# A change to a kernel

A Trainium2 kernel in raw Bass. Each change is traced through the code before it is run; then its result is given, and at the end why.

## The inputs

From the reference program:

~~~python
D_MODEL = 1024
BATCH = 1
SEQ = 512
DEPTH = 2
HEAD_DIM = 64
FOURIER_WIDTH = D_MODEL // 4
FOURIER_CH = HEAD_DIM
N_FOURIER_GROUPS = FOURIER_WIDTH // FOURIER_CH
ATTN_WIDTH = D_MODEL // 2
N_Q_HEADS = ATTN_WIDTH // HEAD_DIM
N_KV_HEADS = 2
KV_WIDTH = N_KV_HEADS * HEAD_DIM
MEM_WIDTH = D_MODEL // 4
N_MEM_HEADS = MEM_WIDTH // HEAD_DIM
N_MEM = 256
MIX_WIDTH = FOURIER_WIDTH + ATTN_WIDTH + MEM_WIDTH
IN_WIDTH = FOURIER_WIDTH + ATTN_WIDTH + 2 * KV_WIDTH + MEM_WIDTH
WINDOW = 128
BLOCK = 128
ROPE_THETA = 10000.0
D_FF = -(-8 * D_MODEL // (3 * 256)) * 256
EPS = 1e-6
NEG_INF = -1e30
D_FF_2 = 2816
NORM_EPS = 1e-6
LRU_WIDTH = 512
LRU_HEADS = 8
LRU_HEAD_DIM = LRU_WIDTH // LRU_HEADS
LRU_CONV_WIDTH = 4
LRU_C = 8.0
MLA_HEADS = 8
QK_NOPE_DIM = 64
QK_ROPE_DIM = 32
V_HEAD_DIM = 64
Q_LORA_RANK = 384
KV_LORA_RANK = 256
Q_BLOCK = 128
CONV_CH = 512
CONV_WIDTH = 31
N_BRANCH = 3
IN_A = 2 * LRU_WIDTH
IN_B = Q_LORA_RANK + KV_LORA_RANK + QK_ROPE_DIM
def setup_inputs(seed=0):
    out = dict(first_inputs(seed))
    for name, value in second_inputs(seed + 1).items():
        if name != "x":
            out[name + "_2"] = value
    return out
def setup_inputs(seed=0):
    import zlib
    import numpy as np
    out = dict(_drawn_inputs(seed))
    spreads = {}
    factors = {'sink': 8.0,
     'ffn1_norm_2': 8.0,
     'mix_norm_2': 4.463,
     'lru_conv_b_2': 2.886,
     'lru_b_gate_2': 25.369,
     'q_norm_2': 8.0,
     'kv_norm_2': 8.0,
     'conv_dw_b_2': 20.977,
     'conv_ln_g_2': 64.0,
     'conv_ln_b_2': 64.0,
     'conv_b_out_2': 47.665,
     'ffn2_norm_2': 8.0,
     'final_norm_2': 21.48,
     'b_in_2': 2.826}
    for name, (base, spread) in spreads.items():
        noise = np.random.default_rng([zlib.crc32(name.encode()), seed]).standard_normal(out[name].shape)
        drawn = base * np.exp(spread * noise) if base else spread * noise
        out[name] = __import__('jax').numpy.asarray(drawn.astype(out[name].dtype))
    for name, factor in factors.items():
        out[name] = (out[name] * factor).astype(out[name].dtype)
    return out
~~~

## The kernel

This version passes the check below. Parts that the changes do not touch are left out, as marked.

~~~python
from contextlib import ExitStack
import numpy as np
import concourse.bass as bass
from concourse import mybir
F32 = mybir.dt.float32
F32R = mybir.dt.float32r
I32 = mybir.dt.int32
ALU = mybir.AluOpType
ACT = mybir.ActivationFunctionType
P = 128
DEPTH = 2
SEQ = 512
# ... lines 13 to 18 left out
HEAD = 64
# ... lines 20 to 90 left out
    before = np.where(i[None, :] >= i[:, None], 0.0, MASKED)
# ... lines 92 to 110 left out
class Tally:
# ... lines 112 to 120 left out
    def one(self, name, by=1):
        self.n[name] = self.n.get(name, 0) + by
        return by
    def now(self, name):
        value = self.n.get(name, 0)
        if self.turn is not None and self.per_turn.get(name, 0):
            value = self.turn * self.per_turn[name] + value
        return value
    def next(self, name, by=1):
        self.one(name, by)
        return self.now(name)
    def turns(self, eng, first, end, per_turn, label):
        start = dict(self.n)
        eng.sem_inc(self.carrier, 1)
        with eng.Fori(first, end) as turn:
# ... lines 136 to 141 left out
            for name in set(self.n):
                made = self.n[name] - shifted.get(name, 0)
                if name in per_turn and made == 0:
                    self.n[name] = start.get(name, 0)
                    continue
                if made != per_turn.get(name, 0):
                    self.wrong.append((label, name, made, self.eng_name))
                self.n[name] = start.get(name, 0) + (end - first) * made
# ... lines 150 to 157 left out
SEVEN_AT = {key: n + 1 for n, key in enumerate(SEVEN_ORDER)}
N_PRODUCTS = len(SEVEN_ORDER)
COPY_AT = {key: n + 1 for n, key in enumerate(key for key in SEVEN_ORDER if key[1] not in ("P4", "P2"))}
# ... lines 161 to 171 left out
def two_blocks(nc, t, out):
# ... lines 173 to 210 left out
    mla_prob = [place(f"mla_prob{i}", [P, ROWS_4], at=at)
                for i, at in enumerate((W_LO + 4 * UNIT, W_HI + 4 * UNIT, BROADCASTS, BROADCASTS + 4 * ROWS_4))]
# ... lines 213 to 236 left out
    X_SUMS = {"B11": 1, "T3": 3, "T2": 5, "B12": 6, "T4": 7, "B21": 8, "T1": 9, "B22": 10}
    X_FORMS = {"B11": (seven_x[:, 0, :], seven_x[:, 1, :]), "T3": (seven_x[:, 2, :], seven_x[:, 3, :]),
               "T2": (seven_x[:, 4, :], seven_x[:, 5, :]), "T4": (seven_x[:, 6, :], seven_x[:, 7, :]),
               "B21": (late_hi[:, 0, :], seven_x[:, 8, :]), "T1": (late_hi[:, 1, :], seven_x[:, 9, :]),
               "B22": (late_hi[:, 2, :], seven_x[:, 10, :])}
# ... lines 242 to 263 left out
    def x_sum(name):
        return x_sums[:, X_SUMS[name], :]
# ... lines 266 to 361 left out
    with stack:
        G = [stack.enter_context(nc.psum_tensor(f"products{i}", [P, 2, SEQ], F32)) for i in range(2)]
        B4, B5, B6, B7 = (stack.enter_context(nc.psum_tensor(f"small{i}", [P, SEQ], F32)) for i in range(4))
        sems = {}
        def sem(name):
            sems[name] = stack.enter_context(nc.semaphore(name))
            return sems[name]
        raw_loaded = [sem("raw_loaded0"), sem("raw_loaded1")]
        hi_ready = sem("hi_ready")
        lo_ready = sem("lo_ready")
        piece_done = sem("piece_done")
        read_out = [sem("read_out0"), sem("read_out1")]
        consts_loaded, x_loaded, rows_zeroed = sem("consts_loaded"), sem("x_loaded"), sem("rows_zeroed")
        ident_loaded, x_rest_loaded = sem("ident_loaded"), sem("x_rest_loaded")
        rows_loaded, pos_loaded, turned = sem("rows_loaded"), sem("pos_loaded"), sem("turned")
        turn_copied, angle, table = sem("turn_copied"), sem("angle"), sem("table")
        xt_copied = sem("xt_copied")
        soft_in, soft_exp, setup_done = sem("soft_in"), sem("soft_exp"), sem("setup_done")
        sin_done = sem("sin_done")
        x_ready = sem("x_ready")
        src_ready = sem("src_ready")
        ah_ready, al_ready = sem("ah_ready"), sem("al_ready")
        sq_ready, sq_used = sem("sq_ready"), sem("sq_used")
        totals_ready = sem("totals_ready")
        sum_ready = sem("sum_ready")
        pow_asked, pow_done = sem("pow_asked"), sem("pow_done")
        diag_ready, spread_read = sem("diag_ready"), sem("spread_read")
# ... lines 389 to 395 stand in the diff
        tok_done, stat_ready, y_scaled, z_ready = (sem(n) for n in ("tok_done", "stat_ready", "y_scaled", "z_ready"))
        mem_loaded, c1_loaded, wf_zeroed, wf_loaded, dft_loaded = (
            sem(n) for n in ("mem_loaded", "c1_loaded", "wf_zeroed", "wf_loaded", "dft_loaded"))
        rot_ready, rot_used, rope_ready = sem("rot_ready"), sem("rot_used"), sem("rope_ready")
        swap_ready, swap_copied = sem("swap_ready"), sem("swap_copied")
        even_read, pe_copied = sem("even_read"), sem("pe_copied")
        four_ready, four_copied = sem("four_ready"), sem("four_copied")
        row_read, chunks_read = sem("row_read"), sem("chunks_read")
        s_ready, m_ready, e_ready, p_ready = (sem(n) for n in ("s_ready", "m_ready", "e_ready", "p_ready"))
        t_ready, pt_ready, o_ready, o_used = (sem(n) for n in ("t_ready", "pt_ready", "o_ready", "o_used"))
        fill_done, fill_read = sem("fill_done"), sem("fill_read")
        gate_zeroed, gate_loaded = sem("gate_zeroed"), sem("gate_loaded")
        branch_ready = sem("branch_ready")
        bias_done, xa_ready = sem("bias_done"), sem("xa_ready")
        gates_ready, sig_ready, e2_ready, v_ready = (sem(n) for n in ("gates_ready", "sig_ready", "e2_ready", "v_ready"))
        conv_done, mean_ready, centred, ln_ready = (sem(n) for n in ("conv_done", "mean_ready", "centred", "ln_ready"))
        gate_ready, merged_ready = sem("gate_ready"), sem("merged_ready")
        gain_loaded, tok_copied, x_added = sem("gain_loaded"), sem("tok_copied"), sem("x_added")
        final_ready, stored = sem("final_ready"), sem("stored")
        Tally.carrier = sem("wait_carrier")
        row_loads = row_copies(t, rows, columns)
        n_setup_loads = 3
        block = stack.enter_context(nc.Block())
        def col(name, l, c, last=P):
            first, step = columns[name]
# ... lines 421 to 482 left out
        def _(sp):
# ... lines 484 to 518 left out
            def by_tokens(w, l, halves):
                for half, units in enumerate(halves):
# ... lines 521 to 582 left out
        def _(pe):
# ... lines 584 to 589 left out
            def piece(blocks, first=True, last=True, n=SEQ, fresh=None, hooks=None, signals=True, into=0, ends=False,
# ... lines 591 to 595 left out
                order = [(b, k) for b, (_, terms) in enumerate(blocks) for k in range(len(terms))]
                if fresh or tell or pairs is not None:
                    order.sort(key=lambda at: at[1])
                for b, k in order:
# ... lines 600 to 607 left out
                    for q, (w, x) in enumerate(((w_hi, hi), (w_hi, lo), (w_lo, hi))):
# ... lines 609 to 613 left out
                if signals:
# ... lines 615 to 623 left out
            def by_tokens(hi, lo, halves, before, last_stage=False):
                p = c.group % 2
                scaled = c.now("y_scaled")
                for half, (banks, units) in enumerate(zip(token_banks(p), halves)):
                    if half and last_stage:
                        pe.wait_ge(tok_copied, 2 * TC)
                    for u, chunks in enumerate(units):
# ... lines 631 to 637 left out
                        for n, t in order:
# ... lines 639 to 641 left out
                            for q, (x, w) in enumerate(((hi, w_hi), (lo, w_hi), (hi, w_lo))):
# ... lines 643 to 673 left out
            def sum_groups(totals, columns=B7[:]):
                pe.wait_ge(totals_ready, c.next("totals_ready"))
                for g, total in enumerate(totals):
# ... lines 677 to 687 left out
            def seven():
                at = {name: c.now(name) for name in SEVEN_TOTALS}
                halves = c.now("half_lo")
                first_unit, first_group = c.unit, c.group
                for v, name in SEVEN_ORDER:
                    slot, pair = (first_unit + v) % 2, (first_group + v) % 2
                    if name == "P1":
                        w, x, out, starts = "A11", "B11", z_bank(pair), True
# ... lines 696 to 700 left out
                    elif name == "P7":
                        w, x, out, starts = "S3", "T3", y_bank(pair), True
# ... lines 703 to 705 left out
                    elif name == "P6":
                        w, x, out, starts = "S2", "T2", z_bank(pair), False
                        pe.wait_ge(part_copied, at["part_copied"] + COPY_AT[v, "P1"])
                    elif name == "P4":
                        w, x, out, starts = "A22", "T4", y_bank(pair), False
# ... lines 711 to 717 left out
                    elif name == "P5":
                        w, x, out, starts = "S1", "T1", z_bank(pair), False
                        pe.wait_ge(form_lo, at["form_lo"] + 3 * v + 3)
                        pe.wait_ge(part_copied, at["part_copied"] + COPY_AT[v, "P6"])
                    else:
                        w, x, out, starts = "S4", "B22", z_bank(pair), False
                        pe.wait_ge(part_copied, at["part_copied"] + COPY_AT[v, "P5"])
                    if v == 0:
                        pe.wait_ge(half_lo, halves + ("P1", "P7", "P6", "P4", "P2", "P5", "P3").index(name) + 1)
                    (wh, wl), (xh, xl) = w_form(w, v, slot), X_FORMS[x]
                    for k in range(4):
                        cut, part = slice(k * P, (k + 1) * P), slice(k * HALF, (k + 1) * HALF)
                        for q, (ww, xx) in enumerate(((wh, xh), (wh, xl), (wl, xh))):
# ... lines 731 to 737 left out
                c.one("half_lo", 7)
# ... lines 739 to 871 left out
            for l in range(DEPTH):
# ... lines 873 to 905 left out
                def during_queries():
# ... lines 907 to 911 left out
                    for j in range(2):
                        for i, name in enumerate(("dft_cos", "dft_sin")):
# ... lines 914 to 931 left out
                def fill_tile(hi, lo, b, part, parts=2, n=SEQ):
# ... lines 933 to 939 left out
                    for k in range(part * DC // parts, (part + 1) * DC // parts):
                        for q, (w, x) in enumerate(((w_hi, hi), (w_hi, lo), (w_lo, hi))):
# ... lines 942 to 1062 left out
            for l in range(DEPTH):
# ... lines 1064 to 1100 left out
                def heads_piece(blocks, copied=False):
# ... lines 1102 to 1105 left out
                    for b, terms in enumerate(blocks):
                        for k, (still, moving) in enumerate(terms):
                            for q, (i, j) in enumerate(((0, 0), (0, 1), (1, 0))):
# ... lines 1109 to 1191 left out
                for _ in c.turns(pe, 0, 2, PER_TURN["w_out"], "w_out"):
                    for j in range(2):
                        take_unit()
                        piece([(P, [(k * 2 * P + b * P, mg_hi[:, k, :], mg_lo[:, k, :]) for k in range(last)])
                               for b in range(2)], last=False, signals=False)
# ... lines 1197 to 1201 left out
        def _(act):
            c = Tally("scalar")
            c.n.update(read_out0=1, read_out1=1, sq_used=1)
            def split_hi(loads=2):
# ... lines 1206 to 1208 left out
                act.activation(w_hi[:, s, :], raw[:, s, :], ACT.Copy).then_inc(hi_ready, 1)
# ... lines 1210 to 1235 left out
            def highs_of_x(gain, l, fresh=True):
                for i in range(DC):
# ... lines 1238 to 1240 left out
                    act.activation(a_hi[:, i, :], xT[:, i, :], ACT.Copy, scale=col(gain, l, i)).then_inc(ah_ready, 1)
            def operand_and_squares(gain, l):
                split_hi()
                for i in range(DC):
                    act.wait_ge(x_ready, c.next("x_ready"))
                    c.apart(act)
                    act.activation(a_hi[:, i, :], xT[:, i, :], ACT.Copy, scale=col(gain, l, i)).then_inc(ah_ready, 1)
                    act.activation(entry_squares[:, i, :], xT[:, i, :], ACT.Square).then_inc(sq_ready, 1)
                    c.one("sq_used")
            def squares_of_x():
                for i in range(DC):
                    if i >= 3:
                        act.wait_ge(sq_used, c.now("sq_used") - 2)
                    act.activation(X[:, (0, 2, 3)[i % 3], :], xT[:, i, :], ACT.Square).then_inc(sq_ready, 1)
                    c.one("sq_used")
            def high_and_square(chunks, gain):
                group_read()
                c.apart(act)
                for i in chunks if gain else ():
                    c.apart(act)
                    act.activation(a_hi[:, i, :], xT[:, i, :], ACT.Copy, scale=col(*gain, i)).then_inc(ah_ready, 1)
                for i in chunks:
                    if i >= 3:
                        act.wait_ge(sq_used, c.now("sq_used") - 2)
                    act.activation(X[:, (0, 2, 3)[i % 3], :], xT[:, i, :], ACT.Square).then_inc(sq_ready, 1)
# ... lines 1266 to 1273 stand in the diff
                    s = c.split % 2
                    c.split += 1
                    act.wait_ge(raw_loaded[s], c.next(f"raw_loaded{s}", 32))
                    if v >= 2:
                        act.wait_ge(seven_done, at["seven_done"] + SEVEN_AT[v - 2, "P2"])
                    whole = raw[:, s, :].rearrange("p (k b n) -> p k b n", b=2, n=P)[:, :, 0, :]
                    act.activation(quads_of(w_forms("AA", v, s)[0]), whole, ACT.Copy).then_inc(form_hi, 1)
                def high_sums(name, v, n):
                    act.wait_ge(sums_ready, at["sums_ready"] + 2 * v + n)
                    s = (c.split - 1) % 2
                    act.activation(w_forms(name, v, s)[0], w_pair_sum(name, v, s), ACT.Copy).then_inc(form_hi, 1)
                def high_a22(v):
                    s = (c.split - 1) % 2
                    if v >= 2:
                        act.wait_ge(seven_done, at["seven_done"] + SEVEN_AT[v - 1, "P4"])
                    act.activation(quads_of(w_form("A22", v, s)[0]), quarter(s, A22), ACT.Copy).then_inc(form_hi, 1)
                def copied(v, name, dst, src):
                    act.wait_ge(seven_done, at["seven_done"] + SEVEN_AT[v, name])
                    act.activation(dst, src, ACT.Copy).then_inc(part_copied, 1)
                def high_of_h(p):
                    act.wait_ge(h_ready, at["h_ready"] + p + 1)
                    act.wait_ge(seven_done, at["seven_done"] + SEVEN_AT[N_SEVEN - 1, LAST_USE[p]])
                    act.activation(h_hi[:, 2 * p:2 * p + 2, :], h_full[:, 2 * p:2 * p + 2, :], ACT.Copy).then_inc(hh_ready, 1)
                for i in range(N_PLAIN):
                    if i == 0:
                        unit_done()
                    else:
                        act.wait_ge(piece_done, c.next("piece_done"))
                        high_aa(0)
                    group_read()
# ... lines 1304 to 1312 stand in the diff
                        high_a22(0)
                        act.wait_ge(piece_done, c.next("piece_done"))
                        half_high("B21")
                        half_high("T1")
                    group_skipped()
                first = c.group
                for v in range(N_SEVEN + 2):
                    pair = (first + v) % 2
                    last = v == N_SEVEN - 1
                    if v == N_SEVEN:
                        for p in (0, 1, 2):
                            high_of_h(p)
                    if 1 <= v <= N_SEVEN:
                        copied(v - 1, "P5", out_quarter(v - 1, 1, 1), z_bank(1 - pair))
                    if v < N_SEVEN - 1:
                        high_aa(v + 1)
                    elif last:
                        act.wait_ge(seven_done, at["seven_done"] + SEVEN_AT[v - 1, "P2"])
                        split_hi()
                    if v < N_SEVEN:
                        if v and v % 2 == 0:
                            act.wait_ge(h_ready, at["h_ready"] + max(N_PLAIN, v // 2))
                        copied(v, "P1", out_quarter(v, 0, 0), z_bank(pair))
                    if v == 0:
                        copied(v, "P7", p7_tile(v), y_bank(pair))
                        half_high("B22")
# ... lines 1339 to 1386 left out
            def by_tokens(halves):
                for half, (banks, units) in enumerate(zip(token_banks(c.group % 2), halves)):
# ... lines 1389 to 1399 left out
            def last_tokens():
                act.dma_start(final_gain[:], t["final_norm_2"].partition_broadcast(P)).then_inc(gain_loaded, 16)
                for half, units in enumerate(FF_UNITS):
                    for u in range(len(units) - 1):
# ... lines 1404 to 1406 left out
                        for m in {1: range(4), 3: range(4, 2 * TC)}.get(u, ()) if not half else ():
                            act.wait_ge(turned, n_param_tiles + DC + 1 + m)
                            act.activation(out_tok[:, m // 2, m % 2 * SEQ:(m % 2 + 1) * SEQ], (B4, B5, B6, B7)[m % 4][:],
                                           ACT.Copy).then_inc(tok_copied, 1)
# ... lines 1411 to 1420 left out
            def latent_attention(leave):
                def exponentials(i, rows):
                    for r in rows if i < MLA_HEADS else ():
# ... lines 1424 to 1426 left out
                        e = act.activation(tile, tile, ACT.Exp, bias=stats[:, 3, at:at + 1], scale=QK ** -0.5,
# ... lines 1428 to 1430 left out
                def turned(half, n):
                    act.wait_ge(t_ready, c.next("t_ready"))
                    act.activation(mla_turned[half][:, 0:n], mla_turn_bank(2 * pair + half)[:, 0:n], ACT.Copy).then_inc(pt_ready, 1)
# ... lines 1434 to 1474 left out
            for i in range(n_param_tiles):
                act.wait_ge(turned, DC + i + 1)
                act.activation(params[:, i * P:(i + 1) * P], (B4, B5)[i % 2][:, 0:P], ACT.Copy).then_inc(turn_copied, 1)
            split_hi()
            for l in range(DEPTH):
# ... lines 1480 to 1489 left out
                for i in range(DC // 2):
                    act.wait_ge(swap_ready, c.next("swap_ready"))
                    act.activation(memT[:, 2 * i:2 * i + 2, :], B6[:], ACT.Copy).then_inc(swap_copied, 1)
                act.wait_ge(swap_copied, c.next("swap_copied", DC // 2))
                c.apart(act)
                for i in range(DC):
                    act.activation(m_hi[:, i, :], memT[:, i, :], ACT.Copy, scale=col("g_mem", l, i)).then_inc(ah_ready, 1)
# ... lines 1497 to 1500 left out
                act.activation(v_tok[:], B6[:], ACT.Copy).then_inc(swap_copied, 1)
                act.wait_ge(four_ready, c.next("four_ready"))
                act.activation(mf[:], B6[:], ACT.Copy).then_inc(four_copied, 1)
# ... lines 1504 to 1507 left out
                def fourier_copy():
# ... lines 1509 to 1513 left out
                    act.activation(dst, src, ACT.Copy).then_inc(four_copied, 1)
                    c.fouriers += 1
                def turn_copy(n):
                    act.wait_ge(t_ready, c.next("t_ready"))
                    act.activation(turned_quad(n), turn_bank(n), ACT.Copy).then_inc(pt_ready, 1)
                def exponentials_of(i):
# ... lines 1520 to 1524 left out
                    for r in range(4):
                        tile, s = prob_rows(i)[:, r, 0:qd["n"]], at + place_of(r)
                        e = act.activation(tile, tile, ACT.Exp, bias=stats[:, 3, s:s + 1], scale=HEAD ** -0.5,
# ... lines 1528 to 1530 left out
                for i in range(len(quads) + 1):
# ... lines 1532 to 1534 left out
                    if i == 6:
                        act.wait_ge(swap_ready, c.next("swap_ready"))
                        act.activation(vm_tok[:], fill_bank, ACT.Copy).then_inc(swap_copied, 1)
# ... lines 1538 to 1561 left out
                for n, i in enumerate(mix_order):
# ... lines 1563 to 1567 left out
                    act.activation(a_hi[:, i, :], X[:, 2 + n % 2, :], ACT.Copy).then_inc(ah_ready, 1)
# ... lines 1569 to 1579 left out
            for l in range(DEPTH):
# ... lines 1581 to 1597 left out
                for i in range(LC):
                    for j, name in enumerate(("b_r", "b_i")):
# ... lines 1600 to 1604 left out
                def lru_powers(i):
# ... lines 1606 to 1609 left out
                    act.activation(lru_tanh[i % 2], sig[:, i, 0, :], ACT.Tanh, scale=once)
                    act.activation(lru_square[i % 2], sig[:, i, 0, :], ACT.Exp, scale=twice)
                    act.activation(sig[:, i, 0, :], sig[:, i, 0, :], ACT.Exp, scale=once).then_inc(e2_ready, 1)
                def high_of_lru(i):
                    act.wait_ge(v_ready, c.next("v_ready"))
                    act.activation(ya_hi[:, i, :], gelu[:, i, :], ACT.Copy).then_inc(ah_ready, 1)
# ... lines 1616 to 1624 left out
                for i in range(LC):
                    act.activation(sig[:, i, 1, :], sig[:, i, 1, :], ACT.Sqrt, scale=-1.0).then_inc(root_done, 1)
# ... lines 1627 to 1656 left out
                for i in sum(RANKS, ()):
                    act.wait_ge(src_ready, c.next("src_ready"))
                    act.activation(a_hi[:, i, :], craw[:, i, :], ACT.Copy).then_inc(ah_ready, 1)
# ... lines 1660 to 1663 left out
                def even_heads(tile, first):
# ... lines 1665 to 1667 left out
                    act.activation(tile[0:HEAD, first:first + 4:2, :], G[p][0:HEAD, :, :], ACT.Copy).then_inc(even_read, 1)
                def whole_piece(dst, blocks, done=None):
# ... lines 1670 to 1672 left out
                    copied = act.activation(dst, G[p][:, 0:blocks, :], ACT.Copy)
# ... lines 1674 to 1685 left out
                def leave():
                    i = next(pair)
                    act.wait_ge(o_ready, c.next("o_ready"))
                    act.activation(yb_hi[:, i, :], mla_out[i % 2], ACT.Copy).then_inc(ah_ready, 1)
                    for chunk in LEFT_CHUNKS[i]:
                        act.activation(a_hi[:, chunk, :], xT[:, chunk, :], ACT.Copy,
                                       scale=col("mix_norm", l, chunk)).then_inc(ah_ready, 1)
# ... lines 1693 to 1712 left out
                def merged(j, half):
# ... lines 1714 to 1716 left out
                    act.activation(mg_hi[:, 2 * j:2 * j + 2, :], X[:, 2 * half:2 * half + 2, :], ACT.Copy).then_inc(ah_ready, 1)
                for j in range(0, DC // 2, 2):
                    for half in range(2):
                        unit_done()
                        gate(2 * half, (2 * (j + half) + 2 * DC, 2 * (j + half) + 1 + 2 * DC))
                        if j == 0 and half == 0:
                            for i in range(LC):
                                act.wait_ge(ln_ready, c.next("ln_ready"))
                                c.apart(act)
                                act.activation(conv[:, i, :], conv[:, i, :], ACT.Silu, bias=col("ln_b", l, i),
                                               scale=col("ln_g", l, i)).then_inc(act_step, c.one("act_step"))
                                act.wait_ge(act_step, c.now("act_step"))
                                act.activation(yc_hi[:, i, :], conv[:, i, :], ACT.Copy).then_inc(ah_ready, 1)
# ... lines 1730 to 1740 left out
        def _(dve):
            c = Tally("vector")
            def settled():
                dve.wait_ge(dve_step, c.now("dve_step"))
            def stepped(ins):
                ins.then_inc(dve_step, c.one("dve_step"))
            def split_lo(loads=2):
# ... lines 1748 to 1751 left out
                dve.tensor_tensor(w_lo[:, s, :], raw[:, s, :], w_hi[:, s, :].bitcast(F32), ALU.subtract).then_inc(lo_ready, 1)
# ... lines 1753 to 1793 left out
            def lows_of_x(i, gain, l):
                dve.wait_ge(ah_ready, c.next("ah_ready"))
                dve.scalar_tensor_tensor(a_lo[:, i, :], xT[:, i, :], col(gain, l, i), a_hi[:, i, :].bitcast(F32),
                                         ALU.mult, ALU.subtract).then_inc(al_ready, c.one("al_ready"))
# ... lines 1798 to 1811 left out
            def low_of(dst, full, hi, signal):
                dve.wait_ge(ah_ready, c.next("ah_ready"))
                dve.tensor_tensor(dst, full, hi.bitcast(F32), ALU.subtract).then_inc(sems[signal], 1)
            def group_totals(groups, squares, signals=True):
# ... lines 1816 to 1818 left out
                for group in groups:
                    for i in group[1:]:
                        total = dve.tensor_tensor(squares[group[0]], squares[group[0]], squares[i], ALU.add)
                        if i == chunks[-1] and signals:
# ... lines 1823 to 1826 left out
            def group_means(groups, columns=B7[:], sums=1):
                dve.wait_ge(sum_ready, c.next("sum_ready", sums))
                for g, group in enumerate(groups):
# ... lines 1830 to 1832 left out
            def group_diagonals(groups, squares):
                dve.wait_ge(pow_done, c.next("pow_done"))
                for g, group in enumerate(groups):
# ... lines 1836 to 1866 left out
            def by_tokens(halves, gain, l, next_gain):
                p = c.group % 2
                first, second = token_banks(p)
                for half, units in enumerate(halves):
# ... lines 1871 to 1899 left out
            def last_tokens(scale):
                first, second = token_banks(c.group % 2)
                def add(i, half):
                    dst = out_tok[:, i, half * SEQ:(half + 1) * SEQ]
                    dve.scalar_tensor_tensor(dst, (first, second)[half][i], scale, dst, ALU.mult, ALU.add).then_inc(
# ... lines 1905 to 1913 left out
                        dve.scalar_tensor_tensor(out_tok[:, i, channels], out_tok[:, i, channels], mean_sq[:, i:i + 1],
                                                 final_gain[:, channels], ALU.mult, ALU.mult).then_inc(final_ready, 1)
                for half, units in enumerate(FF_UNITS):
                    for u in range(len(units) - 1):
                        piece()
                        if not half or u < len(units) - 2:
                            split_lo()
                        if half and u == 0:
                            dve.wait_ge(stat_ready, c.next("stat_ready", TC))
                            stepped(dve.tensor_scalar(stats[:, 2, 0:TC], stats[:, 0, 0:TC], 1.0 / D, EPS, ALU.mult, ALU.add))
                    if not half:
                        dve.wait_ge(tok_done, c.next("tok_done", TC))
                        split_lo()
                        dve.wait_ge(tok_copied, 2 * TC)
                        for i in range(TC):
                            add(i, 0)
                settled()
                dve.wait_ge(gain_loaded, 16)
                for i in range(TC):
                    dve.wait_ge(tok_done, c.next("tok_done"))
                    add(i, 1)
                    dve.wait_ge(x_added, c.now("x_added"))
                    if i:
                        apply(i - 1)
                    root(i)
# ... lines 1939 to 1954 stand in the diff
                    dve.tensor_tensor(lo, x_sum(name), hi.bitcast(F32), ALU.subtract).then_inc(half_lo, c.one("half_lo"))
                def first_sums(v):
                    s = c.split % 2
                    c.split += 1
                    dve.wait_ge(raw_loaded[s], c.next(f"raw_loaded{s}", 32))
                    if v >= 2:
                        dve.wait_ge(seven_done, at["seven_done"] + SEVEN_AT[v - 2, "P6"])
                    s3, s2 = (quads_of(w_sum(name, v, s)) for name in ("S3", "S2"))
                    stepped(dve.tensor_tensor(s3, quarter(s, A11), quarter(s, A21), ALU.subtract))
                    settled()
                    dve.tensor_tensor(s2, quarter(s, A22), s3, ALU.subtract).then_inc(sums_ready, 1)
                def other_sums(v):
                    s = (c.split - 1) % 2
                    if v >= 2:
                        dve.wait_ge(seven_done, at["seven_done"] + SEVEN_AT[v - 2, "P3"])
                    s2, s4, s1 = (quads_of(w_sum(name, v, s)) for name in ("S2", "S4", "S1"))
                    dve.wait_ge(sums_ready, at["sums_ready"] + 2 * v + 1)
                    stepped(dve.tensor_tensor(s4, quarter(s, A12), s2, ALU.subtract))
                    dve.tensor_tensor(s1, quarter(s, A21), quarter(s, A22), ALU.add).then_inc(sums_ready, 1)
                def low_aa(v):
                    s = (c.split - 1) % 2
                    hi, lo = w_forms("AA", v, s)
                    whole = raw[:, s, :].rearrange("p (k b n) -> p k b n", b=2, n=P)[:, :, 0, :]
                    dve.wait_ge(form_hi, at["form_hi"] + 4 * v + 1)
                    if v >= 2:
                        dve.wait_ge(seven_done, at["seven_done"] + SEVEN_AT[v - 2, "P2"])
                    dve.tensor_tensor(quads_of(lo), whole, quads_of(hi).bitcast(F32), ALU.subtract).then_inc(form_lo, 1)
                def low_sums(name, v, n):
# ... lines 1983 to 1987 left out
                    dve.tensor_tensor(lo, w_pair_sum(name, v, s), hi.bitcast(F32), ALU.subtract).then_inc(form_lo, 1)
                def low_a22(v):
# ... lines 1990 to 1994 left out
                    dve.tensor_tensor(quads_of(lo), quarter(s, A22), quads_of(hi).bitcast(F32), ALU.subtract).then_inc(lo_ready, 1)
                def with_p7(v):
                    dve.wait_ge(part_copied, at["part_copied"] + COPY_AT[v, "P5"])
                    out = out_quarter(v, 1, 1)
                    dve.tensor_tensor(out, out, p7_tile(v), ALU.add).then_inc(c22_ready, 1)
                def with_p4(v, pair):
                    dve.wait_ge(part_copied, at["part_copied"] + COPY_AT[v, "P6"])
                    dve.wait_ge(seven_done, at["seven_done"] + SEVEN_AT[v, "P4"])
                    out = out_quarter(v, 1, 0)
                    dve.tensor_tensor(out, out, y_bank(pair), ALU.add).then_inc(c21_ready, 1)
                def with_p2(v, pair):
                    dve.wait_ge(seven_done, at["seven_done"] + SEVEN_AT[v, "P2"])
                    out = out_quarter(v, 0, 0)
                    dve.tensor_tensor(out, out, w_bank(pair), ALU.add).then_inc(c11_ready, 1)
                def gated(v):
                    dve.wait_ge(silu_ready, at["silu_ready"] + N_PLAIN + v // 2 + 1)
                    dve.wait_ge(part_copied, at["part_copied"] + COPY_AT[v, "P3"])
                    for ready in (c11_ready, c21_ready, c22_ready):
                        dve.wait_ge(ready, at[ready.name] + v + 1)
                    dve.tensor_tensor(up_tiles(v), up_tiles(v), gate_tiles(v), ALU.mult).then_inc(h_ready, 1)
                def low_of_h(p):
                    dve.wait_ge(hh_ready, c.next("hh_ready"))
                    two = slice(2 * p, 2 * p + 2)
                    dve.tensor_tensor(h_lo[:, two, :], h_full[:, two, :], h_hi[:, two, :].bitcast(F32),
# ... lines 2019 to 2032 stand in the diff
                        low_aa(0)
                        low_sums("SS", 0, 2)
                        low_sums("S1S4", 0, 3)
                        low_a22(0)
                    piece()
                    p = group()
                    scaled(X[:, 2:4, :], p, rs)
                    dve.wait_ge(silu_ready, at["silu_ready"] + i + 1)
                    dve.wait_ge(read_out[p], c.now(f"read_out{p}"))
# ... lines 2042 to 2057 stand in the diff
                for v in range(N_SEVEN):
                    pair = (first + v) % 2
                    last = v == N_SEVEN - 1
                    if last:
                        split_lo()
                    else:
                        first_sums(v + 1)
                    if v:
                        with_p7(v - 1)
                    if not last:
                        low_aa(v + 1)
                    if v == 0:
                        half_low("B22")
                    elif v % 2 == 0:
                        gated(v - 1)
                    if not last:
                        other_sums(v + 1)
                        low_sums("SS", v + 1, 2)
                    else:
                        low_of_h(0)
                    with_p4(v, pair)
                    if not last:
                        low_sums("S1S4", v + 1, 3)
                        low_a22(v + 1)
                    else:
# ... lines 2083 to 2093 left out
            def ffn(gain, l, post, scale, between=None, early=False, next_gain=None, squares=True, last=False):
# ... lines 2095 to 2102 left out
                if last:
                    last_tokens(scale)
# ... lines 2105 to 2107 left out
                for i in range(2):
                    for j in range(2):
# ... lines 2110 to 2120 left out
                        taken(dve.scalar_tensor_tensor(x2, G[p][:], scale, x2, ALU.mult, ALU.add), p)
# ... lines 2122 to 2124 left out
            def latent_attention(leave, beside, first_other, rest_of_other):
# ... lines 2126 to 2139 left out
                def scale(h):
# ... lines 2141 to 2153 left out
                scale(0)
                maxima(2, row_order)
                scale(1)
                rest_of_other()
                for pair in range(MLA_HEADS // 2):
# ... lines 2159 to 2164 left out
                    scale(2 * pair + 2)
# ... lines 2166 to 2171 left out
                    scale(a)
# ... lines 2173 to 2257 left out
            for l in range(DEPTH):
# ... lines 2259 to 2275 left out
                for i in range(DC):
                    dve.wait_ge(ah_ready, c.next("ah_ready"))
                    dve.scalar_tensor_tensor(m_lo[:, i, :], memT[:, i, :], col("g_mem", l, i), m_hi[:, i, :].bitcast(F32),
                                             ALU.mult, ALU.subtract).then_inc(al_ready, c.one("al_ready"))
# ... lines 2280 to 2323 left out
                def fill_evict(n):
# ... lines 2325 to 2330 left out
                    if n < 2:
# ... lines 2332 to 2334 left out
                        stepped(dve.tensor_tensor(folded[:, n, SEQ // 2:SEQ], early, late_half, ALU.subtract))
# ... lines 2336 to 2341 left out
                def maxima_of(i):
# ... lines 2343 to 2356 left out
                    if qd["sink"] is None:
                        negated = dve.tensor_scalar(stats[:, 3, four], stats[:, 0, four], -HEAD ** -0.5, None, ALU.mult)
                    else:
# ... lines 2360 to 2363 left out
                        negated = dve.tensor_tensor(stats[:, 2, four], stats[:, 3, four], below, ALU.subtract)
                    negated.then_inc(m_ready, 1)
# ... lines 2366 to 2672 left out
                            merged_ready, c.one("merged_ready"))
                        dve.wait_ge(merged_ready, c.now("merged_ready"))
                        low_of(mg_lo[:, two, :], gates, mg_hi[:, two, :], "hl_ready")
                        c.one("hl_ready")
                dve.wait_ge(hl_ready, c.now("hl_ready"))
                begin_sum()
                for j in range(4):
                    piece()
                    p = group()
                    x2 = xT[:, 2 * j:2 * j + 2, :]
                    taken(dve.tensor_tensor(x2, x2, G[p][:], ALU.add), p)
                    split_lo()
                    dve.wait_ge(read_out[p], c.now(f"read_out{p}"))
                    low_and_square((2 * j, 2 * j + 1), ("ffn2_norm", l))
                ffn("ffn2_norm", l, None, 0.5, early=True, next_gain=("ffn1_norm", l + 1) if l + 1 < DEPTH else None,
                    last=l + 1 == DEPTH)
        @block.gpsimd
        def _(pool):
            c = Tally("gpsimd")
            def token_roots():
                for i in range(TC):
                    pool.wait_ge(pow_asked, c.next("pow_asked"))
                    root = mean_sq[:, i:i + 1]
                    pool.tensor_tensor(root, root, minus_half[:, i:i + 1], ALU.pow).then_inc(pow_done, 1)
            def inverse_roots(*counts):
# ... lines 2698 to 2703 stand in the diff
            pool.wait_ge(x_loaded, 16)
            pool.wait_ge(x_rest_loaded, 16)
            for l in range(DEPTH):
                pool.wait_ge(x_ready, c.next("x_ready", DC))
                c.apart(pool)
                pool.dma_start(mem_tok[:], t["mem"].rearrange("o (t p) d -> p (o t) d", p=P)).then_inc(mem_loaded, 16)
                inverse_roots(TC)
                for name, tile in c1.items():
                    at, n = CONSTS[name]
                    pool.dma_start(tile[:], t["consts"][:, at:at + n]).then_inc(c1_loaded, 16)
                pool.memset(wf[:], 0.0).then_inc(wf_zeroed, 1)
                pool.wait_ge(wf_zeroed, c.next("wf_zeroed"))
                c.apart(pool)
                for half in range(2):
                    pool.dma_start(wf[half * HEAD:(half + 1) * HEAD, :, half * HEAD:(half + 1) * HEAD],
                                   t["w_fourier"][bass.ds(l, 1), half::2].rearrange("o j c e -> c (o j) e")).then_inc(wf_loaded, 16)
                inverse_roots(MEM // P)
                pool.wait_ge(fill_done, c.next("fill_done", 4))
                c.apart(pool)
                pool.dma_start(dft[:], t["dft"].rearrange("(t p) i n -> p t i n", p=P)).then_inc(dft_loaded, 16)
                c.one("fill_done", 4)
                c.one("x_ready", DC)
# ... lines 2726 to 2735 stand in the diff
                pool.wait_ge(gate_zeroed, c.next("gate_zeroed"))
                c.apart(pool)
                for half in range(2):
                    for i in range(2):
                        pool.dma_start(
                            gate_w[half * HEAD:(half + 1) * HEAD, :, i, half * HEAD:(half + 1) * HEAD],
                            t["lru_w_gate_2"][bass.ds(l, 1), half::2, :, i * HEAD:(i + 1) * HEAD].rearrange("o j c e -> c (o j) e"),
# ... lines 2743 to 2748 stand in the diff
def row_copies(t, rows, columns):
    whole = {"g_pre_mix": "g_pre_mix", "g_mem": "g_mem", "g_grp": "g_grp", "g_post_mix": "g_post_mix",
             "g_pre_ffn": "g_pre_ffn", "g_post_ffn": "g_post_ffn", "ffn1_norm": "ffn1_norm_2",
             "mix_norm": "mix_norm_2", "conv4_b": "lru_conv_b_2", "lambda": "lru_lambda_2", "q_norm": "q_norm_2",
             "kv_norm": "kv_norm_2", "dw_b": "conv_dw_b_2", "ln_g": "conv_ln_g_2", "ln_b": "conv_ln_b_2",
             "conv_b_out": "conv_b_out_2", "ffn2_norm": "ffn2_norm_2"}
    biases = {"b_a": 0, "b_b": IN_B, "b_c": IN_C, "b_g": IN_G}
    counts = dict(PARAM_ROWS, dw_w=CONV_TAPS * LC)
    out = []
    for name, n in counts.items():
        first, step = columns[name]
        if name != "dw_w":
            dst = rows[first % P:first % P + DEPTH * n, first // P, :]
        if name in whole:
            out.append((dst, t[whole[name]].rearrange("l (c p) -> (l c) p", p=P)))
            continue
        if name == "conv4_w":
            out.append((dst, t["lru_conv_w_2"].rearrange("l k (c p) -> (l k c) p", p=P)))
            continue
        if name == "final_norm":
            out.append((dst, t["final_norm_2"].rearrange("(c p) -> c p", p=P)))
            continue
        for l in range(DEPTH):
            at = first + l * step
# ... lines 2773 to 2808 left out
~~~

## The check

Each version is built for the chip and then run in the instruction-level simulator with its race detector on. The run must end, and the outputs must be finite and agree with the reference within bounds. A version can fail by a data race, a semaphore race, a deadlock, NaN or inf, wrong values, a read of memory that it has not written, or a refusal by the build. The simulator fills memory that was never written with NaN and refuses most reads of bytes that still belong to an earlier tile. The race detector takes semaphore waits and drains, with what follows from them, as order. Queue order serves between TensorE's matmuls and transposes, except in the row-tile case below; on another engine it does not order a compute instruction's write after an earlier compute instruction's read, whatever the distance. It also counts as data races, when nothing orders them, two engines on one PSUM bank and 32-partition quadrant, reads included; two matmuls from different row tiles of one tiling mode into one bank and quadrant; and two Pool instructions in which different Q7 cores both read or both write the same 16 partitions, the cores being counted from each operand's start partition. A wait on an engine's compute instruction covers its earlier compute instructions. Most reads of SBUF or PSUM bytes last written under another tensor's name are refused, padding included.

## Change 1, to the kernel above

~~~diff
--- before.py
+++ after.py
@@ -389,7 +389,9 @@
         root_asked, root_done = sem("root_asked"), sem("root_done")
         dve_step, act_step, pool_step = sem("dve_step"), sem("act_step"), sem("pool_step")
         silu_ready, h_ready, hh_ready, hl_ready = (sem(n) for n in ("silu_ready", "h_ready", "hh_ready", "hl_ready"))
-        half_ready, half_hi, half_lo = sem("half_ready"), sem("half_hi"), sem("half_lo")
+        half_hi, half_lo = sem("half_hi"), sem("half_lo")
+        quarters_ready, negated, t4_ready = sem("quarters_ready"), sem("negated"), sem("t4_ready")
+        t_landed = {name: sem("landed_" + name) for name in ("T3", "T1", "T2")}
         seven_done, part_copied = sem("seven_done"), sem("part_copied")
         sums_ready, form_hi, form_lo = sem("sums_ready"), sem("form_hi"), sem("form_lo")
         c11_ready, c21_ready, c22_ready = sem("c11_ready"), sem("c21_ready"), sem("c22_ready")
@@ -1266,8 +1268,12 @@
                     c.one("sq_used")
             def seven():
                 at = {name: c.now(name) for name in SEVEN_TOTALS}
-                halves = c.now("half_ready")
-                c.one("half_ready", 4)
+                def begin_sums():
+                    act.wait_ge(quarters_ready, c.next("quarters_ready"))
+                    act.activation(x_sum("T3"), x_sum("B12"), ACT.Copy, scale=-1.0).then_inc(negated, 1)
+                    act.activation(x_sum("T1"), x_sum("B11"), ACT.Copy, scale=-1.0).then_inc(negated, 1)
+                    act.activation(x_sum("T2"), x_sum("B11"), ACT.Copy).then_inc(negated, 1)
+                    c.one("quarters_ready")
                 def half_high(name):
                     act.activation(X_FORMS[name][0], x_sum(name), ACT.Copy).then_inc(half_hi, 1)
                 def high_aa(v):
@@ -1304,9 +1310,14 @@
                     act.activation(X[:, 0:2, :], X[:, 0:2, :], ACT.Silu).then_inc(silu_ready, 1)
                     if i == 0:
                         unit_done()
-                        for n, name in enumerate(("B11", "T3", "T2", "T4")):
-                            act.wait_ge(half_ready, halves + n + 1)
+                        begin_sums()
+                        half_high("B11")
+                        for name in ("T3", "T2"):
+                            act.wait_ge(t_landed[name], c.next("landed_" + name, 16))
                             half_high(name)
+                        act.wait_ge(t_landed["T1"], c.next("landed_T1", 16))
+                        act.wait_ge(t4_ready, c.next("t4_ready"))
+                        half_high("T4")
                     else:
                         high_sums("SS", 0, 1)
                         high_sums("S1S4", 0, 2)
@@ -1939,16 +1950,14 @@
                 apply(TC - 1)
             def seven(gain, l):
                 at = {name: c.now(name) for name in SEVEN_TOTALS}
-                def halves(first, slots, signals):
+                def halves(first, slots):
                     for k in range(4):
                         out = x_sums[:, slots[0]:slots[1] + 1:slots[1] - slots[0], k * HALF:(k + 1) * HALF]
                         made = dve.scalar_tensor_tensor(out, xT[:, first + k, :].rearrange("p (h n) -> p h n", h=2),
                                                         col(gain, l, first + k), rs[:].rearrange("p (h n) -> p h n", h=2),
                                                         ALU.mult, ALU.mult)
-                        if signals and k == 3:
-                            made.then_inc(half_ready, c.one("half_ready"))
-                        else:
-                            stepped(made)
+                        if k == 3:
+                            made.then_inc(quarters_ready, 1)
                 def half_low(name):
                     dve.wait_ge(half_hi, c.next("half_hi"))
                     hi, lo = X_FORMS[name]
@@ -2019,14 +2028,16 @@
                                       ALU.subtract).then_inc(hl_ready, c.one("hl_ready"))
                 for i in range(N_PLAIN):
                     if i:
-                        for name in ("B11", "T3", "T2", "T4"):
+                        dve.wait_ge(t4_ready, c.now("t4_ready"))
+                        for name in ("T2", "T4"):
                             half_low(name)
                     if i:
                         piece()
                     scaled(X[:, 0:2, :], group(), rs)
                     if i == 0:
-                        halves(0, (1, 6), True)
-                        halves(4, (8, 10), False)
+                        halves(0, (1, 6))
+                        halves(4, (8, 10))
+                        c.one("quarters_ready", 2)
                     else:
                         first_sums(0)
                         other_sums(0)
@@ -2042,16 +2053,12 @@
                     dve.tensor_tensor(h_full[:, 2 * i:2 * i + 2, :], X[:, 2:4, :], X[:, 0:2, :], ALU.mult).then_inc(h_ready, 1)
                     if i == 0:
                         split_lo()
-                        settled()
-                        dve.wait_ge(half_ready, c.now("half_ready"))
-                        stepped(dve.tensor_tensor(x_sum("T1"), x_sum("B12"), x_sum("B11"), ALU.subtract))
-                        dve.tensor_tensor(x_sum("T3"), x_sum("B22"), x_sum("B12"), ALU.subtract).then_inc(half_ready, c.one("half_ready"))
-                        settled()
-                        dve.tensor_tensor(x_sum("T2"), x_sum("B22"), x_sum("T1"), ALU.subtract).then_inc(
-                            half_ready, c.one("half_ready"))
-                        dve.wait_ge(half_ready, c.now("half_ready"))
+                        dve.wait_ge(quarters_ready, c.now("quarters_ready"))
+                        half_low("B11")
+                        half_low("T3")
+                        dve.wait_ge(t_landed["T2"], c.next("landed_T2", 16))
                         dve.tensor_tensor(x_sum("T4"), x_sum("B21"), x_sum("T2"), ALU.subtract).then_inc(
-                            half_ready, c.one("half_ready"))
+                            t4_ready, c.one("t4_ready"))
                 half_low("B21")
                 half_low("T1")
                 first = c.group
@@ -2698,6 +2705,15 @@
                 for n in counts:
                     pool.wait_ge(pow_asked, c.next("pow_asked"))
                     pool.tensor_tensor(mean_sq[:, 0:n], mean_sq[:, 0:n], minus_half[:, 0:n], ALU.pow).then_inc(pow_done, 1)
+            def token_sums():
+                pool.wait_ge(negated, c.next("negated"))
+                pool.wait_ge(quarters_ready, c.next("quarters_ready", 2))
+                pool.dma_start(x_sum("T3"), x_sum("B22"), accum_op=ALU.add).then_inc(t_landed["T3"], 16)
+                pool.wait_ge(negated, c.next("negated"))
+                pool.dma_start(x_sum("T1"), x_sum("B12"), accum_op=ALU.add).then_inc(t_landed["T1"], 16)
+                pool.wait_ge(negated, c.next("negated"))
+                pool.wait_ge(t_landed["T3"], c.next("landed_T3", 16))
+                pool.dma_start(x_sum("T2"), x_sum("T3"), accum_op=ALU.add).then_inc(t_landed["T2"], 16)
             pool.memset(minus_half[:], -0.5).then_inc(pool_step, 1)
             pool.memset(mean_sq[:], 1.0).then_inc(pool_step, 1)
             pool.wait_ge(pool_step, 2)
@@ -2726,10 +2742,12 @@
                 inverse_roots(TC, TC, TC)
                 token_roots()
                 inverse_roots(TC)
+                token_sums()
                 token_roots()
             c.one("piece_done", 2 * 19)
             for l in range(DEPTH):
                 inverse_roots(TC)
+                token_sums()
                 pool.wait_ge(piece_done, c.next("piece_done", 16))
                 c.apart(pool)
                 pool.memset(gate_w[:], 0.0).then_inc(gate_zeroed, 1)
@@ -2743,6 +2761,7 @@
                         ).then_inc(gate_loaded, 16)
                 c.one("piece_done", 80 - 16)
                 inverse_roots(TC, 2 * TC, TC, TC)
+                token_sums()
             token_roots()
     if Tally.wrong:
         raise ValueError(sorted({w[:3] for w in Tally.wrong}))
~~~

### Trace

1. The hunks, in order.
 - Semaphores: `half_ready` goes; `quarters_ready`, `negated`, `t4_ready` and three `landed_*` semaphores come.
 - ACT `seven`: `begin_sums` writes x_sums slots 3 (T3), 9 (T1) and 5 (T2) from slots 6 (B12) and 1 (B11).
 - ACT at i == 0: the order of `half_high` stays B11, T3, T2, T4, with waits on the landed semaphores and `t4_ready`.
 - DVE `halves`: only k == 3 signals, on `quarters_ready`; the `stepped` calls go.
 - DVE at i > 0: only T2 and T4 lows remain there, behind `t4_ready`.
 - DVE `halves` calls: two per `seven`, and `c.one("quarters_ready", 2)`.
 - DVE end of i == 0: T1, T3 and T2 subtractions go; lows of B11 and T3 come in, then T4 after `landed_T2`.
 - Pool: `token_sums` with three accumulating DMAs on slots 3, 9 and 5.
 - Pool call sites: one `token_sums()` per FFN, three in all.

2. Arithmetic. The old code made T1 = B12 − B11, T3 = B22 − B12, T2 = B22 − T1. The new one makes T3 = −B12 + B22, T1 = −B11 + B12, T2 = B11 + T3 = B11 + B22 − B12. These agree, and T4 = B21 − T2 is unchanged. The formulas close.

3. Counts for the first `seven`. DVE raises `quarters_ready` to 1 after B11/B12 and to 2 after B21/B22. ACT waits for 1, then adds 1 to its tally, so the next `seven` waits for 3. Pool waits for 2 by `c.next("quarters_ready", 2)`, then for 4. ACT raises `negated` to 1, 2, 3, which Pool meets one at a time; the second `seven` uses 4, 5, 6. Each landed semaphore rises by 16 per `seven` and each waiter adds 16. One producer feeds each semaphore, and ACT completes its activations in queue order, so no wait on `negated` is met by a wrong increment.

4. Does dropping `stepped` from k = 0, 1, 2 leave those writes unordered? A wait on an engine's compute instruction covers its earlier compute instructions, so `quarters_ready` 1 covers all four writes of B11 and B12, and 2 covers all eight. The removed `settled()` is replaced by `dve.wait_ge(quarters_ready, c.now("quarters_ready"))` before DVE reads its own sums. This closes. The name `negated` is also assigned inside `maxima_of`, but as a local of that function, and the DVE program never uses the semaphore.

5. Deadlock through Pool's queue? In the first block `token_sums` stands after `inverse_roots(TC)` and before the closing `token_roots()`; in the second it follows the first `inverse_roots(TC)` and the last of four. `halves` multiplies by `rs`, so the power request for that norm precedes it. Pool then waits for ACT's three copies, which need only `quarters_ready`. ACT waits for T3, T2 and T1 landed before T4, DVE makes T4 after `landed_T2`, and DVE's B11 and T3 lows need `half_hi` 1 and 2, which ACT gives before it waits for T4. No cycle appears. The later `gate_w` memset does not feed `seven`.

6. Operands. An accumulating DMA belongs to the GpSimd queue by the Trainium skill's DMA page, and all three are issued by `pool`. Sources and destinations are whole x_sums slots in SBUF. ACT's copies with `scale=-1.0` are ordinary. The dtype of `x_sums` is in lines left out; nothing printed shows a cast.

7. Which storage do the forms use? `X_FORMS` puts the low part of B11 in seven_x slot 1, T3 in 3, T2 in 5, T4 in 7, B21 in 8, T1 in 9, B22 in 10. Those are exactly the `X_SUMS` slots. The definitions are left out, but the matching numbers indicate one storage with the low written over its sum. High parts go to slots 0, 2, 4, 6; slot 6 is B12. The new ACT wait on `t_landed["T1"]` before `half_high("T4")` fits that: T1's DMA reads B12, which T4's high part overwrites. The shared storage is therefore taken as the reading that the printed lines support.

8. Overwritten sums are now checked for pending readers.
 - B11, slot 1: ACT reads it for T1 and T2 in `begin_sums`, before `half_high("B11")`. DVE's `half_low("B11")` waits for `half_hi` 1, which covers those reads. Closed.
 - B12, slot 6: read by ACT's first copy and T1's DMA; overwritten by `half_high("T4")` after `landed_T1`. Closed.
 - T2, slot 5: `half_low("T2")` waits at i = 1 behind `t4_ready`, after T4's read. Closed.
 - B22, slot 10: read by T3's DMA, with `half_low("B22")` only at v == 0. Closed.

9. T3, slot 3, remains. Its readers are `half_high("T3")` and Pool's `pool.dma_start(x_sum("T2"), x_sum("T3"), accum_op=ALU.add)`. Its overwriter is `half_low("T3")`, which executes `dve.tensor_tensor(lo, x_sum(name), hi.bitcast(F32), ALU.subtract)` with lo in slot 3. What does the overwrite wait for? `half_hi` 2, from ACT's `half_high("T3")`, which itself waits for `landed_T3` = 16. Nothing there involves the T2 DMA.

10. Following both branches from `landed_T3` = 16: Pool issues the T2 DMA, which reads slot 3 and signals only `landed_T2`. ACT meanwhile makes T3's high part and raises `half_hi` to 2; DVE then writes slot 3. DVE's `dve.wait_ge(t_landed["T2"], c.next("landed_T2", 16))` stands after `half_low("T3")`, so it protects only T4. The DMA read and the DVE write are unordered. The old code took the T3 low at i = 1, when all the sums existed. The DMA also carries about 2 µs of fixed time by the Trainium skill, so overlap is plausible in time; if the low lands first, T2 is summed from the residue.

11. The T1 copy and DMA: `half_low("T1")` comes after `half_high("T1")`, which follows ACT's `landed_T1` wait, and no other DMA reads slot 9. PE order P1, P7, P6, P4 matches the `half_lo` order B11, T3, T2, T4. Neither adds a fault. Whether a DMA after a wait needs `c.apart(pool)` lies in lines left out and is not decided.

12. Weighing: values, counts and queue order hold. The one fault is the write of T3's low part over slot 3 against the T2 DMA's read of the same bytes, missing an edge in the first `seven` on every schedule. Wrong values would be a possible consequence, met later. The forecast is a data race reported at that pair.

Verdict before the run: it fails with a data race (chance of passing: 6 in 100).

### Result

The version failed with a data race.

~~~text
RaceCondition: Single-core race (core 0)
WRITE(seven_x_87) without proper synchronization with prior op READ(x_sums_95) that updates landed_T2 to 16, but this WRITE only waited on landed_T2 >= 0. The prior op is SDMA packets on SWDGE queue 0 (qPoolDynamic) engines 0,1,2,3,4,5,6,7,8,9,10,11,12,13,14,15 (#14 on engine 0).
Prior Instruction I-33891 :  PL DMACopy wait:S[landed_T3]>=16 out=[dt.float32@x_sums_95_set+5120:[[11264, 128], [1, 1024]]] in=[dt.float32@x_sums_95_set+3072:[[11264, 128], [1, 1024]]] queue=qPoolDynamic mode=Copy oob_is_err=True cce_op=AluOpType.add single_packet=False ant_dge_precooked=False  update:S[landed_T2]+=16
Current Instruction I-26863 : DVE TensorTensor wait:S[half_hi]>=2 out=[dt.float32r@seven_x_87_set+3072:[[11264, 128], [1, 1024]]] in=[dt.float32@x_sums_95_set+3072:[[11264, 128], [1, 1024]], dt.float32@seven_x_87_set+2048:[[11264, 128], [1, 1024]]] op=AluOpType.subtract  update:S[half_lo]++1
~~~

## Trying a fix

Step 10 found it. I-26863, waiting only on `half_hi` >= 2, is `half_low("T3")`; its +3072 output is slot 3, which I-33891, Pool's T2 DMA, reads before `landed_T2` reaches 16. The existing DVE wait on that semaphore must precede this write, not merely T4.

~~~diff
--- before.py
+++ after.py
@@ -2056,6 +2056,6 @@
                         dve.wait_ge(quarters_ready, c.now("quarters_ready"))
                         half_low("B11")
+                        dve.wait_ge(t_landed["T2"], c.next("landed_T2", 16))
                         half_low("T3")
-                        dve.wait_ge(t_landed["T2"], c.next("landed_T2", 16))
                         dve.tensor_tensor(x_sum("T4"), x_sum("B21"), x_sum("T2"), ALU.subtract).then_inc(
                             t4_ready, c.one("t4_ready"))
~~~

The full count of `landed_T2` now orders the T2 DMA's read before slot 3 is overwritten. No count changes. The DMA needs only `quarters_ready`, `negated` and `landed_T3`, none of which depends on T3's low part, so the moved wait adds no cycle. The other printed overwrites of slots 1, 5, 6, 9 and 10 already follow their readers. A race resting on left-out lines, hidden by this first report, is the remaining risk; passing is likely. Chance of passing: 84 in 100.

The patched version passed the check.

The pass confirms that waiting for `landed_T2` at 16 before `half_low("T3")` closes the reported race and brings no deadlock or wrong values; it was not run on a chip. The patch cures the fault and keeps all three accumulating DMAs. It gives up the overlap of T3's low part with the T2 DMA.

## Why change 1 failed

The rule that decides the case is in the Trainium skill's DMA page: only the full count of a DMA's completion semaphore shows that the transfer is over. The event that made its source ready says nothing about when the source has been read.

Before the change no T2 sum read T3: DVE subtracted `x_sum("T1")` from `x_sum("B22")`, and the T3 low came later, at i = 1.

A chip would be exposed too: bytes overwritten before the DMA reads them put T3's residue into T2. Not run.

The trace in hindsight. Steps 9 and 10 decided it, and they hold.

Step 7 rested on left-out definitions and inferred shared storage from matching slot numbers; the message settles it for slot 3, since it reports the write under `seven_x_87` as a race with the read under `x_sums_95`, at the same offset and row length. For the T2 DMA, step 6's open dtype is settled as well: it is `dt.float32` on both sides. Step 11 left `c.apart(pool)` undecided; the patched version issues all three DMAs without that call in `token_sums` and passes, so the check does not require one there. No second fault was named.

To carry over. When a DMA, accumulating or not, reads bytes that a compute engine later overwrites, check that the write is ordered after the full count of that DMA's completion semaphore, directly or through other waits, and not merely after the event that made the source ready.
